# Two layers of four gated mixing branches and a convolved feed-forward

A Trainium2 kernel in raw Bass, and a series of changes to it. Each change is traced through the code, then its result is given.

Each of the two layers normalises `xr`, projects it through weight slabs, runs four branches, merges them under sigmoid gates, projects the result back into `xr`, and then does the same with a gated feed-forward of 11 column blocks. The sync queue streams 68 slabs per layer through the six slots of `wf`, the vector queue splits off each slab's low bf16 part into `wl`, and the tensor queue multiplies in three bf16 passes into eight PSUM banks. The scalar queue applies activations and per-partition scales, and the GPSIMD queue does powers and SBUF products. Order between queues comes from counting semaphores that are never reset: `slab_in`, `low_ready` and `slab_done` for the slabs, `x_new` for additions into `xr`, one `Steps` counter per engine and phase, and `ff_act` and `ff_dve` for the feed-forward. `slab_done` starts at `RING`, and `x_new`, `mg_dve` and `ff_dve` start at `START`, and the wait targets include those offsets.

## The inputs

The reference program's inputs, by name, type and shape:

~~~text
x: float32 [1, 256, 1024]
g_mix: float32 [2, 1024]
w_in: float32 [2, 1024, 6816]
lb_logits: float32 [2, 256]
g_hg_out: float32 [2, 64]
g_q_lat: float32 [2, 256]
w_uq: float32 [2, 256, 384]
g_kv_lat: float32 [2, 128]
w_ukv: float32 [2, 128, 512]
g_qk_q: float32 [2, 96]
g_qk_k: float32 [2, 96]
conv_w: float32 [2, 31, 256]
conv_b: float32 [2, 256]
conv_ln_g: float32 [2, 256]
conv_ln_b: float32 [2, 256]
w_branch: float32 [2, 4, 256, 1024]
w_out: float32 [2, 1024, 1024]
g_ffn: float32 [2, 1024]
w_up: float32 [2, 1024, 5632]
ffn_conv_w: float32 [2, 3, 5632]
ffn_conv_b: float32 [2, 5632]
w_down: float32 [2, 2816, 1024]
~~~

## The kernel

This version passes the check below. Parts that the changes do not touch are left out, as marked.

~~~python
from contextlib import ExitStack
import numpy as np
import concourse.bass as bass
from concourse import mybir
F32 = mybir.dt.float32
BF16 = mybir.dt.bfloat16
ALU = mybir.AluOpType
ACT = mybir.ActivationFunctionType
AX = mybir.AxisListType
P = 128
L = 2
T = 256
D = 1024
KT = D // P
TT = T // P
NH = 4
HD = 64
NOPE, ROPE = 64, 32
QK = NOPE + ROPE
CK = 31
FF = 2816
J = FF // 256
BW = 16
NB = T // BW
EPS = 1e-6
RING = 6
SLAB = 2048
START = 1
AHEAD = 4
PROJ = [(0, 256), (256, 256), (512, 256), (768, 256), (1024, 256), (1280, 160),
        (1440, 256), (1696, 256), (1952, 256), (2208, 256), (2464, 256)]
S_HQ, S_HF, S_HV, S_HG, S_CQ, S_KV, S_CA, S_CG, S_SQ, S_SK, S_SV = range(11)
S_GATE = len(PROJ)
S_BR = S_GATE + 16
S_WO = S_BR + 4
S_FF = S_WO + 4
NSLAB = S_FF + 3 * J
GATE0 = 2720
BRANCH_ORDER = [3, 2, 1, 0]
def slab_v(j):
    return S_FF + 3 * j - 1 if not (isinstance(j, int) and j == 0) else S_FF
def slab_g(j):
    return slab_v(j) + 1
def slab_d(j):
    return S_FF + 3 * j + 4 if not (isinstance(j, int) and j == J - 1) else S_FF + 3 * J - 1
CONST = {}
MIXP = {}
FFP = {}
def columns(table, spec):
    at = 0
    for name, width in spec:
        table[name] = (at, at + width)
        at += width
    return at
NCONST = columns(CONST, [("ident", P), ("headones", P), ("blk8", 8), ("ends", T), ("headmask", 2),
                         ("neg", 384), ("ge", 384), ("lt", 384), ("cos", 32), ("sin", 32),
                         ("one", 1), ("minushalf", 1)])
NMIXP = columns(MIXP, [("g_mix", KT), ("g_hg", 1), ("g_q", 2), ("g_kv", 1), ("g_qk", 2 * QK),
                       ("conv_w", 2 * CK), ("conv_b", 2), ("ln_g", 2), ("ln_b", 2)])
NWU = 2 * NH * QK + NH * 128
NFFP = columns(FFP, [("g_ffn", KT), ("w", 3 * 2 * J * 2), ("b", 2 * J * 2)])
class Steps:
    def __init__(self, book, sem, name, start=0):
        self.sem, self.order, self.start = sem, [], start
        self.known = book.get(name, [])
        book[name] = self.order
    def mark(self, step):
        self.order.append(step)
        return self.sem
    def total(self, l):
        return l * len(self.known) + self.start
    def at(self, l, step):
        if step not in self.known:
            return 1
        return l * len(self.known) + (self.known.index(step) + 1 + self.start)
def program(nc, book, x, slabs, lb_logits, consts, mixp, wup, ffp, out):
    ctx = ExitStack()
    with ctx:
        def sb(name, shape, dt=F32):
            return ctx.enter_context(nc.sbuf_tensor(name, [P] + shape, dt))
        def sem(name):
            return ctx.enter_context(nc.semaphore(name))
        def steps(name, start=0):
            return Steps(book, sem(name), name, start)
        wf = sb("wf", [RING, SLAB])
        wl = sb("wl", [RING, SLAB], BF16)
        wh = wf[:, :, :].bitcast(BF16)[:, :, 1::2]
        xr = sb("xr", [TT, D])
        xn = sb("xn", [TT, D])
        hh = sb("hh", [KT, T], BF16)
        hl = sb("hl", [KT, T], BF16)
        h32 = sb("h32", [2, 2 * T])
        gates = sb("gates", [4, KT, T])
        mgtmp = sb("mgtmp", [2, 2 * T])
        fx = sb("fx", [4112])
        def view(tensor2, at, *dims):
            n = int(np.prod(dims))
            v_ = tensor2[:, at:at + n]
            names = " ".join("abcd"[:len(dims)])
            sizes = {x_: d_ for x_, d_ in zip("abcd", dims)}
            return v_.rearrange(f"p ({names}) -> p {names}", **sizes) if len(dims) > 1 else v_
        g0, g1, g2, g3 = (gates[:, b_, :, :].rearrange("p k t -> p (k t)") for b_ in range(4))
        g23 = gates[:, 2:4, :, :].rearrange("p b k t -> p (b k t)")
# ... lines 104 to 112 left out
        def c_(name):
            return cst[:, CONST[name][0]:CONST[name][1]]
        def m_(name, a=0, n=None):
            lo, hi = MIXP[name]
            return pm[:, lo + a:(hi if n is None else lo + a + n)]
        def f_(name, a=0, n=None):
            lo, hi = FFP[name]
            return pf[:, lo + a:(hi if n is None else lo + a + n)]
# ... lines 121 to 169 left out
        bank = [ctx.enter_context(nc.psum_tensor(f"bank{i}", [P, 512], F32)) for i in range(8)]
        x_in, const_in, logits_in, mixp_in, wu_in, ffp_in = (sem(n) for n in ("x_in", "const_in", "logits_in", "mixp_in", "wu_in", "ffp_in"))
        slab_in = [sem(f"slab_in{i}") for i in range(RING)]
        low_ready = sem("low_ready")
        slab_done = sem("slab_done")
        x_new = sem("x_new")
        setup = sem("setup")
        setup_act = sem("setup_act")
        pool_setup = sem("pool_setup")
        out_done = sem("out_done")
        nm_pe, nm_act, nm_dve, nm_pool = (steps(f"norm_{e}") for e in ("pe", "act", "dve", "pool"))
        hg_pe, hg_act, hg_dve, hg_pool = (steps(f"hgrn_{e}") for e in ("pe", "act", "dve", "pool"))
        la_pe, la_act, la_dve, la_pool = (steps(f"latent_{e}") for e in ("pe", "act", "dve", "pool"))
        cv_pe, cv_act, cv_dve, cv_pool = (steps(f"conv_{e}") for e in ("pe", "act", "dve", "pool"))
        sk_pe, sk_act, sk_dve, sk_pool = (steps(f"stick_{e}") for e in ("pe", "act", "dve", "pool"))
        mg_pe, mg_act, mg_pool = (steps(f"merge_{e}") for e in ("pe", "act", "pool"))
        mg_dve = steps("merge_dve", START)
        ff_act, ff_dve = sem("ffn_act"), sem("ffn_dve")
        FA = ["v0", "v1", "g0", "g1", "silu", "high"]
        FD = ["v0a", "v1a", "v0b", "v1b", "g0a", "g1a", "g0b", "g1b", "mul", "low"]
        def ffa(l, j, step):
            return l * (J * len(FA)) + j * len(FA) + (FA.index(step) + 1)
        def ffd(l, j, step):
            return l * (J * len(FD)) + j * len(FD) + (FD.index(step) + 1 + START)
        def x_at(l, n):
            return l * 8 + (n + START)
        def slab_at(l, n):
            return l * NSLAB + (n + 1)
        def done_at(l, n):
            return l * NSLAB + (n + 1 + RING)
        uses = {}
        last_use = {}
        ring_at = [0]
        def use(name, reader, label, banks=6, where=None):
            b = where if where is not None else ring_at[0] % banks
            if where is None:
                ring_at[0] += 1
            uses[name] = (b, last_use.get(b))
            last_use[b] = (reader, label)
        for kp in range(4):
            use(f"n1{kp}", nm_act, f"1s{kp}1")
# ... lines 211 to 214 left out
        def after(n, *names):
            pieces.setdefault(n, []).extend(names)
# ... lines 217 to 251 left out
        for i in range(4):
            for r in range(4):
                use(f"br{i}{r}", mg_dve, f"m{i}{r}")
        for a in range(4):
            uses[f"wo{a}"] = (4 + a, last_use.get(4 + a))
# ... lines 257 to 259 left out
        def bank_of(name):
            return bank[uses[name][0]]
        def wait_bank(eng, l, name):
            before = uses[name][1]
            if before is not None:
                eng.wait_ge(before[0].sem, before[0].at(l, before[1]))
        def blocks(ap2):
            return ap2.rearrange("p c (b w) -> p (c b) w", w=BW)
        def tap_of(j, half, c, tap):
            lo = FFP["w"][0] + (half * 2 + c) * 3 + tap
            return pf[:, lo + j * 12:lo + j * 12 + 1] if isinstance(j, int) else pf[:, bass.ds(j * 12 + lo, 1)]
        def bias_of(j, half, c):
            lo = FFP["b"][0] + half * 2 + c
            return pf[:, lo + j * 4:lo + j * 4 + 1] if isinstance(j, int) else pf[:, bass.ds(j * 4 + lo, 1)]
        block = ctx.enter_context(nc.Block())
        @block.sync
        def _(sp):
            sp.dma_start(xr[:, :, :], x.rearrange("(t p) d -> p t d", p=P)).then_inc(x_in, 16)
            sp.dma_start(cst[:, :], consts).then_inc(const_in, 16)
            sp.dma_start(lbx[:, 0, :], lb_logits).then_inc(logits_in, 16)
            with sp.Fori(0, L) as l:
                sp.wait_ge(mg_dve.sem, mg_dve.total(l))
                sp.dma_start(pm[:, :], mixp[l, :, :]).then_inc(mixp_in, 16)
                sp.dma_start(wu, wup[l, :, :]).then_inc(wu_in, 16)
                def load(n, slot, first=False):
                    sp.dma_start(wf[:, slot, :], slabs[l, n, :, :]).then_inc(slab_in[slot], 16)
                for n in range(2, RING):
                    sp.wait_ge(slab_done, done_at(l, last_in_slot(n) - NSLAB))
                    load(n, n)
                sp.wait_ge(slab_done, done_at(l, -1))
                load(1, 1)
                load(0, 0)
                for n in range(RING, S_FF + 5):
                    sp.wait_ge(slab_done, done_at(l, n - RING))
                    load(n, n % RING)
                    if n == 11:
                        sp.wait_ge(ff_dve, l * (J * len(FD)) + START)
                        sp.dma_start(pf[:, :], ffp[l, :, :]).then_inc(ffp_in, 16)
                with sp.Fori(0, 4) as i:
                    for m in range(6):
                        n = i * 6 + (S_FF + 5 + m)
                        sp.wait_ge(slab_done, done_at(l, i * 6 + (S_FF + 5 + m - RING)))
                        load(n, (S_FF + 5 + m) % RING)
                for n in range(S_FF + 29, NSLAB):
                    sp.wait_ge(slab_done, done_at(l, n - RING))
                    load(n, n % RING)
            sp.wait_ge(x_new, 8 * L + START)
            sp.dma_start(out.rearrange("(t p) d -> p t d", p=P), xr[:, :, :]).then_inc(out_done, 16)
            sp.wait_ge(out_done, 16)
        @block.tensor
        def _(pe):
            pe.sem_inc(slab_done, RING)
            pe.wait_ge(const_in, 16)
            pe.wait_ge(pool_setup, 1)
            def mm3(o_, wt_h, wt_l, a_h, a_l, first, last, stationary_weight):
                passes = ((wt_h, a_h), (wt_h, a_l), (wt_l, a_h))
                for i_, (w_, a_) in enumerate(passes):
                    lt, rh = (w_, a_) if stationary_weight else (a_, w_)
                    ins = nc.tensor.matmul(o_, lt, rh, start=first and i_ == 0, stop=last and i_ == 2)
                return ins
            def mm(o_, lt, rh, first=True, last=True):
                return nc.tensor.matmul(o_, lt, rh, start=first, stop=last)
            def tr(o_, in_, n=P):
                return nc.tensor.transpose(o_, in_, ident)
            def norm(l, w):
                for kp in range(4):
                    if kp == 0:
                        pe.wait_ge(nm_dve.sem, nm_dve.at(l, f"{w}xn1"))
                    wait_bank(pe, l, f"n{w}{kp}")
                    b = bank_of(f"n{w}{kp}")
                    for c in range(2):
                        for t in range(TT):
                            ins = tr(b[:, c * T + t * P:c * T + t * P + P], xn[:, t, (2 * kp + c) * P:(2 * kp + c + 1) * P])
                    ins.then_inc(nm_pe.mark(f"{w}T{kp}"), 1)
            def column_slab(b, slot, chunks=2):
                for c in range(chunks):
                    for kt in range(KT):
                        a = kt * 256 + c * P
                        ins = mm3(b[:, c * T:(c + 1) * T], wh[:, slot, a:a + P], wl[:, slot, a:a + P],
                                  hh[:, kt, :], hl[:, kt, :], kt == 0, kt == KT - 1, True)
                return ins
            def token_columns(b, slot, off, width, at):
                for t in range(TT):
                    for kt in range(KT):
                        a = kt * 256 + off
                        ins = mm3(b[:, at + t * width:at + (t + 1) * width], wh[:, slot, a:a + width],
                                  wl[:, slot, a:a + width], hh[:, kt, t * P:(t + 1) * P],
                                  hl[:, kt, t * P:(t + 1) * P], kt == 0, kt == KT - 1, False)
                return ins
            def row_slab(slot, ah, al, first, last):
                for t in range(TT):
                    for n in range(2):
                        for kt in range(2):
                            a = kt * D + n * 512
                            ins = mm3(bank[4 + 2 * t + n][:, :], wh[:, slot, a:a + 512], wl[:, slot, a:a + 512],
                                      ah[:, kt, t * P:(t + 1) * P], al[:, kt, t * P:(t + 1) * P],
                                      first and kt == 0, last and kt == 1, False)
                return ins
            with pe.Fori(0, L) as l:
# ... lines 359 to 476 left out
                for n in range(S_BR):
                    if n == 0:
                        pe.wait_ge(nm_dve.sem, nm_dve.at(l, "1lo3"))
                    pe.wait_ge(low_ready, slab_at(l, n))
                    wait_bank(pe, l, f"slab{n}")
                    b, slot = bank_of(f"slab{n}"), n % RING
# ... lines 483 to 487 left out
                    else:
                        ins = column_slab(b, slot)
                    ins.then_inc(slab_done, 1)
                    for name in pieces.get(n, []):
                        piece(name)
                ready = {3: (sk_dve, "lo"), 2: (cv_dve, "lo"), 1: (la_dve, "lo"), 0: (hg_dve, "lo")}
                for i, br in enumerate(BRANCH_ORDER):
                    n = S_BR + i
                    slot = n % RING
                    pe.wait_ge(low_ready, slab_at(l, n))
                    pe.wait_ge(ready[br][0].sem, ready[br][0].at(l, ready[br][1]))
                    for r in range(4):
# ... lines 500 to 506 left out
                        if r < 3:
                            ins.then_inc(mg_pe.mark(f"br{i}{r}"), 1)
                        else:
                            ins.then_inc(slab_done, 1)
                for a in range(4):
                    wait_bank(pe, l, f"wo{a}")
                for s_ in range(4):
                    n = S_WO + s_
                    pe.wait_ge(low_ready, slab_at(l, n))
                    pe.wait_ge(mg_dve.sem, mg_dve.at(l, f"lo{s_}"))
                    row_slab(n % RING, mh[:, 2 * s_:2 * s_ + 2, :], ml[:, 2 * s_:2 * s_ + 2, :],
                             s_ == 0, s_ == 3).then_inc(slab_done, 1)
                norm(l, 2)
                def up_step(j, jp, slot_v, slot_g):
                    for half, n, slot in ((0, slab_v(j), slot_v), (1, slab_g(j), slot_g)):
                        pe.wait_ge(low_ready, slab_at(l, n))
                        if not isinstance(j, int) or j >= 2:
                            pe.wait_ge(ff_dve, ffd(l, j - 2, "v1b" if half == 0 else "g1b"))
                        column_slab(bank[2 * jp + half], slot).then_inc(slab_done, 1)
                def down_step(j, jp, slot, first, last):
                    pe.wait_ge(low_ready, slab_at(l, slab_d(j)))
                    pe.wait_ge(ff_dve, ffd(l, j, "low"))
                    row_slab(slot, gh[:, jp], gl[:, jp], first, last).then_inc(slab_done, 1)
                pe.wait_ge(nm_dve.sem, nm_dve.at(l, "2lo3"))
                up_step(0, 0, slab_v(0) % RING, slab_g(0) % RING)
                up_step(1, 1, slab_v(1) % RING, slab_g(1) % RING)
                pe.wait_ge(x_new, x_at(l, 4))
                down_step(0, 0, slab_d(0) % RING, True, False)
                with pe.Fori(0, (J - 3) // 2) as i:
                    up_step(i * 2 + 2, 0, slab_v(2) % RING, slab_g(2) % RING)
                    down_step(i * 2 + 1, 1, slab_d(1) % RING, False, False)
                    up_step(i * 2 + 3, 1, slab_v(3) % RING, slab_g(3) % RING)
                    down_step(i * 2 + 2, 0, slab_d(2) % RING, False, False)
                up_step(J - 1, 0, slab_v(J - 1) % RING, slab_g(J - 1) % RING)
                down_step(J - 2, 1, slab_d(J - 2) % RING, False, False)
                down_step(J - 1, 0, slab_d(J - 1) % RING, False, True)
        @block.scalar
        def _(act):
            act.wait_ge(setup, 3)
            nc.scalar.activation(lbx[:, 3, :], lbx[:, 2, :], ACT.Exp).then_inc(setup_act, 1)
            def norm(l, w):
                act.wait_ge(x_new, x_at(l, 0 if w == 1 else 4))
                for t in range(TT):
                    nc.scalar.activation(xn[:, t, :], xr[:, t, :], ACT.Square, accum_out=ss[:, t:t + 1]).then_inc(nm_act.mark(f"{w}sq{t}"), 1)
                for kp in range(4):
                    act.wait_ge(nm_pe.sem, nm_pe.at(l, f"{w}T{kp}"))
                    if kp >= 2:
                        act.wait_ge(nm_dve.sem, nm_dve.at(l, f"{w}lo{kp - 2}"))
                    for c in range(2):
                        g = m_("g_mix", 2 * kp + c, 1) if w == 1 else f_("g_ffn", 2 * kp + c, 1)
                        nc.scalar.activation(h32[:, kp % 2, c * T:(c + 1) * T], bank_of(f"n{w}{kp}")[:, c * T:(c + 1) * T],
                                             ACT.Copy, scale=g).then_inc(nm_act.mark(f"{w}s{kp}{c}"), 1)
            with act.Fori(0, L) as l:
                act.wait_ge(mixp_in, l * 16 + 16)
                norm(l, 1)
                def task(name):
                    b = bank_of(name) if name in uses else None
# ... lines 564 to 621 left out
                        for c in range(2):
                            nc.scalar.activation(csig[:, c, :], b[:, c * T:(c + 1) * T], ACT.Sigmoid, scale=m_("ln_g", c, 1), bias=m_("ln_b", c, 1)).then_inc(cv_act.mark(f"sig{c}"), 1)
                    elif name == "cvy":
                        act.wait_ge(cv_pool.sem, cv_pool.at(l, "y"))
                        nc.scalar.activation(yh[:, 2, :, :].rearrange("p c t -> p (c t)"), y32[2], ACT.Copy).then_inc(cv_act.mark("hi"), 1)
                    else:
                        raise ValueError(name)
                tasks = {7: ["lat_q0", "lat_q1", "lat_kv0", "lat_kv1"], 8: ["kdT", "vT"],
                         14: ["z0", "z1", "z2", "z3"], 15: ["qkT0", "qkT1", "qkT2", "qkT3"],
                         17: ["exps"], 18: ["wT0", "wT1", "wT2", "wT3"], 20: ["skv", "osq"],
                         21: ["pT0", "pT1", "pT2", "pT3"], 22: ["lnB", "lav"], 24: ["cvy"], 25: ["hgy"]}
                def whole(ap2):
                    return ap2[:, :, :].rearrange("p c t -> p (c t)")
                for n in range(S_BR):
                    b = bank_of(f"slab{n}")
                    act.wait_ge(slab_done, done_at(l, n))
                    if n == S_HQ:
                        nc.scalar.activation(whole(q), b[:, :], ACT.Sigmoid).then_inc(hg_act.mark("sig_q"), 1)
                    elif n == S_HF:
                        nc.scalar.activation(whole(f), b[:, :], ACT.Sigmoid).then_inc(hg_act.mark("sf"), 1)
                        nc.scalar.activation(whole(k), b[:, :], ACT.Sigmoid, scale=-1.0).then_inc(hg_act.mark("smf"), 1)
                    elif n == S_HV:
                        nc.scalar.activation(whole(v), b[:, :], ACT.Copy).then_inc(hg_act.mark("v"), 1)
                    elif n == S_HG:
                        nc.scalar.activation(whole(gg), b[:, :], ACT.Sigmoid).then_inc(hg_act.mark("sig_g"), 1)
                    elif n == S_CQ:
                        nc.scalar.activation(whole(cqs), b[:, :], ACT.Square).then_inc(la_act.mark("cqs"), 1)
                        for c in range(2):
                            nc.scalar.activation(cqg[:, c, :], b[:, c * T:(c + 1) * T], ACT.Copy, scale=m_("g_q", c, 1)).then_inc(la_act.mark(f"cqg{c}"), 1)
                    elif n == S_KV:
                        nc.scalar.activation(kvs, b[:, 0:T], ACT.Square).then_inc(la_act.mark("kvs"), 1)
# ... lines 653 to 664 left out
                    else:
                        g = n - S_GATE
                        nc.scalar.activation(gates[:, g // 4, 2 * (g % 4):2 * (g % 4) + 2, :].rearrange("p c t -> p (c t)"), b[:, :],
                                             ACT.Sigmoid).then_inc(mg_act.mark(f"gate{g}"), 1)
                    for name in tasks.get(n, []):
                        task(name)
                for r in range(4):
                    act.wait_ge(mg_pool.sem, mg_pool.at(l, f"a3{r}"))
                    nc.scalar.activation(mh[:, 2 * r:2 * r + 2, :].rearrange("p c t -> p (c t)"),
                                         mg[:, 2 * r:2 * r + 2, :].rearrange("p c t -> p (c t)"), ACT.Copy).then_inc(mg_act.mark(f"hi{r}"), 1)
                act.wait_ge(ffp_in, l * 16 + 16)
                norm(l, 2)
                def ff_step(j, jp):
                    for half, (u, n) in enumerate(((u_v, slab_v(j)), (u_g, slab_g(j)))):
                        act.wait_ge(slab_done, done_at(l, n))
                        if half == 0 and (not isinstance(j, int) or j >= 2):
                            act.wait_ge(ff_dve, ffd(l, j - 2, "low"))
                        for c in range(2):
                            tap, bias = tap_of(j, half, c, 2), bias_of(j, half, c)
                            nc.scalar.activation(u[:, jp, c, :], bank[2 * jp + half][:, c * T:(c + 1) * T], ACT.Identity,
                                                 scale=tap, bias=bias).then_inc(ff_act, 1)
                    act.wait_ge(ff_dve, ffd(l, j, "g1b"))
                    nc.scalar.activation(u_g[:, jp, :, :].rearrange("p c t -> p (c t)"), u_g[:, jp, :, :].rearrange("p c t -> p (c t)"), ACT.Silu).then_inc(ff_act, 1)
                    act.wait_ge(ff_dve, ffd(l, j, "mul"))
                    if not isinstance(j, int) or j >= 2:
                        act.wait_ge(slab_done, done_at(l, slab_d(j - 2)))
                    nc.scalar.activation(gh[:, jp, :, :].rearrange("p c t -> p (c t)"), u_v[:, jp, :, :].rearrange("p c t -> p (c t)"), ACT.Copy).then_inc(ff_act, 1)
                ff_step(0, 0)
                ff_step(1, 1)
                with act.Fori(0, (J - 3) // 2) as i:
                    ff_step(i * 2 + 2, 0)
                    ff_step(i * 2 + 3, 1)
                ff_step(J - 1, 0)
        @block.vector
        def _(dve):
            dve.wait_ge(x_in, 16)
            dve.sem_inc(x_new, START)
            dve.sem_inc(mg_dve.sem, START)
            dve.sem_inc(ff_dve, START)
            dve.wait_ge(logits_in, 16)
            l0, l1 = lbx[:, 0, 0:2], lbx[:, 0, 2:4]
            nc.vector.tensor_tensor(lbx[:, 1, 0:2], l0, l1, ALU.max).then_inc(setup, 1)
            dve.wait_ge(setup, 1)
            nc.vector.tensor_tensor(lbx[:, 2, 0:2], l0, lbx[:, 1, 0:2], ALU.subtract).then_inc(setup, 1)
            nc.vector.tensor_tensor(lbx[:, 2, 2:4], l1, lbx[:, 1, 0:2], ALU.subtract).then_inc(setup, 1)
            dve.wait_ge(setup_act, 1)
            e0, e1 = lbx[:, 3, 0:2], lbx[:, 3, 2:4]
            nc.vector.tensor_tensor(lbx[:, 4, 0:2], e0, e1, ALU.add).then_inc(setup, 1)
            dve.wait_ge(setup, 4)
            nc.vector.reciprocal(lbx[:, 5, 0:2], lbx[:, 4, 0:2]).then_inc(setup, 1)
            dve.wait_ge(setup, 5)
            nc.vector.tensor_tensor(lbx[:, 6, 0:2], e0, lbx[:, 5, 0:2], ALU.mult).then_inc(setup, 1)
            nc.vector.tensor_tensor(lbx[:, 6, 2:4], e1, lbx[:, 5, 0:2], ALU.mult).then_inc(setup, 1)
            dve.wait_ge(setup, 7)
# ... lines 719 to 727 left out
            def TTo(out_, a, b, op):
                return nc.vector.tensor_tensor(out_, a, b, op)
            def STT(out_, a, s_, b, op0=ALU.mult, op1=ALU.add):
                return nc.vector.scalar_tensor_tensor(out=out_, in0=a, scalar=s_, in1=b, op0=op0, op1=op1)
            def own(s_, l, step):
                dve.wait_ge(s_.sem, s_.at(l, step))
            def whole(ap2):
                return ap2[:, :, :].rearrange("p c t -> p (c t)")
            with dve.Fori(0, L) as l:
                def split_at(n, slot, uses_before):
                    dve.wait_ge(slab_in[slot], l * (16 * PER_SLOT[slot]) + (16 * (uses_before + 1)))
                    nc.vector.tensor_tensor(wl[:, slot, :], wf[:, slot, :], wh[:, slot, :], ALU.subtract).then_inc(low_ready, 1)
                def split(n):
                    split_at(n, n % RING, n // RING)
                def norm(l, w, extra):
                    for t in range(TT):
                        dve.wait_ge(nm_act.sem, nm_act.at(l, f"{w}sq{t}"))
                    nc.vector.tensor_scalar(ms, ss, 1.0 / D, EPS, ALU.mult, ALU.add).then_inc(nm_dve.mark(f"{w}ms"), 1)
                    for e in extra[:1]:
                        split(e)
                    dve.wait_ge(nm_pool.sem, nm_pool.at(l, f"{w}rs"))
                    for t in range(TT):
                        nc.vector.tensor_scalar(xn[:, t, :], xr[:, t, :], rs[:, t:t + 1], None, ALU.mult).then_inc(nm_dve.mark(f"{w}xn{t}"), 1)
                    for e in extra[1:]:
                        split(e)
                    for kp in range(4):
                        dve.wait_ge(nm_act.sem, nm_act.at(l, f"{w}s{kp}1"))
                        a = hh[:, 2 * kp:2 * kp + 2, :].rearrange("p c t -> p (c t)")
                        nc.vector.tensor_copy(a, h32[:, kp % 2, :]).then_inc(nm_dve.mark(f"{w}hi{kp}"), 1)
                        own(nm_dve, l, f"{w}hi{kp}")
                        nc.vector.tensor_tensor(hl[:, 2 * kp:2 * kp + 2, :].rearrange("p c t -> p (c t)"), h32[:, kp % 2, :], a,
                                                ALU.subtract).then_inc(nm_dve.mark(f"{w}lo{kp}"), 1)
                def low_of(y, s_, act_s, i_):
                    dve.wait_ge(act_s.sem, act_s.at(l, "hi"))
                    nc.vector.tensor_tensor(yl[:, i_, :, :].rearrange("p c t -> p (c t)"), y32[i_],
                                            yh[:, i_, :, :].rearrange("p c t -> p (c t)"), ALU.subtract).then_inc(s_.mark("lo"), 1)
# ... lines 764 to 908 left out
                TAPS = {f"taps{i}": (4 * i, min(4, CK - 4 * i)) for i in range(8)}
                tasks = {0: ["q"], 1: ["f"], 3: ["gg"]}
                def put(n, *names):
                    tasks.setdefault(n, []).extend(names)
# ... lines 913 to 939 left out
                for i, br in enumerate(BRANCH_ORDER):
                    split(S_BR + i + AHEAD)
                    for r in range(4):
                        if r < 3:
                            dve.wait_ge(mg_pe.sem, mg_pe.at(l, f"br{i}{r}"))
                        else:
                            dve.wait_ge(slab_done, done_at(l, S_BR + i))
                        gt = gates[:, br, 2 * r:2 * r + 2, :].rearrange("p c t -> p (c t)")
                        bk = bank_of(f"br{i}{r}")[:, :]
                        if i == 0:
                            dst = mg[:, 2 * r:2 * r + 2, :].rearrange("p c t -> p (c t)")
                        else:
                            dst = mgtmp[:, r % 2, :]
                            if i > 1 or r >= 2:
                                a_, b_ = (i, r - 2) if r >= 2 else (i - 1, r + 2)
                                dve.wait_ge(mg_pool.sem, mg_pool.at(l, f"a{a_}{b_}"))
                        if i == 0:
                            dve.wait_ge(mg_act.sem, mg_act.at(l, "gate15"))
                        TTo(dst, bk, gt, ALU.mult).then_inc(mg_dve.mark(f"m{i}{r}"), 1)
                for r in range(4):
                    dve.wait_ge(mg_act.sem, mg_act.at(l, f"hi{r}"))
                    sl = slice(2 * r, 2 * r + 2)
                    TTo(ml[:, sl, :].rearrange("p c t -> p (c t)"), mg[:, sl, :].rearrange("p c t -> p (c t)"),
                        mh[:, sl, :].rearrange("p c t -> p (c t)"), ALU.subtract).then_inc(mg_dve.mark(f"lo{r}"), 1)
                def renew(l, n, what):
                    dve.wait_ge(slab_done, done_at(l, n))
                    for t in range(TT):
                        for e in range(2):
                            xs = xr[:, t, e * 512:(e + 1) * 512]
                            TTo(xs, xs, bank[4 + 2 * t + e][:, :], ALU.add).then_inc(x_new, 1)
                renew(l, S_WO + 3, "w_out")
                norm(l, 2, [S_FF])
                def ff_step(j, jp):
                    for half, (u, nm) in enumerate(((u_v, "v"), (u_g, "g"))):
                        bk = bank[2 * jp + half]
                        for sh in (1, 2):
                            for c in range(2):
                                if sh == 1:
                                    if c == 0:
                                        dve.wait_ge(ff_act, ffa(l, j, f"{nm}1"))
                                else:
                                    dve.wait_ge(ff_dve, ffd(l, j, f"{nm}{c}a"))
                                STT(u[:, jp, c, sh:T], bk[:, c * T:(c + 1) * T - sh], tap_of(j, half, c, 2 - sh), u[:, jp, c, sh:T]).then_inc(ff_dve, 1)
                    uvf = u_v[:, jp, :, :].rearrange("p c t -> p (c t)")
                    dve.wait_ge(ff_act, ffa(l, j, "silu"))
                    dve.wait_ge(ff_dve, ffd(l, j, "g1b"))
                    TTo(uvf, u_g[:, jp, :, :].rearrange("p c t -> p (c t)"), uvf, ALU.mult).then_inc(ff_dve, 1)
                    dve.wait_ge(ff_act, ffa(l, j, "high"))
                    TTo(gl[:, jp, :, :].rearrange("p c t -> p (c t)"), uvf, gh[:, jp, :, :].rearrange("p c t -> p (c t)"),
                        ALU.subtract).then_inc(ff_dve, 1)
                for n in range(S_FF + 1, S_FF + 5):
                    split(n)
# ... lines 992 to 1006 left out
        @block.gpsimd
        def _(pool):
            nc.gpsimd.memset(cu[:, :, 0:CK - 1], 0.0).then_inc(pool_setup, 1)
            pool.wait_ge(const_in, 16)
            def power(out_, in_, n):
                mh_ = c_("minushalf")
                return nc.gpsimd.tensor_tensor(out_, in_, mh_.to_broadcast([P, n]) if n > 1 else mh_, ALU.pow)
            def TTo(out_, a, b, op):
                return nc.gpsimd.tensor_tensor(out_, a, b, op)
            def whole(ap2):
                return ap2[:, :, :].rearrange("p c t -> p (c t)")
            def own(s_, l, step):
                pool.wait_ge(s_.sem, s_.at(l, step))
            with pool.Fori(0, L) as l:
                def rsqrt_norm(w):
                    pool.wait_ge(nm_dve.sem, nm_dve.at(l, f"{w}ms"))
                    power(rs, ms, 2).then_inc(nm_pool.mark(f"{w}rs"), 1)
                def lag(d):
# ... lines 1025 to 1034 left out
                    if d >= 2:
                        pool.wait_ge(hg_pe.sem, hg_pe.at(l, f"lag{d - 2}"))
                    src = qb if d == 0 else wb
                    TTo(plag[:, d % 2, 0:n].rearrange("p (b w) -> p b w", w=w_), src[:, :, d:BW], kb[:, :, 0:w_],
                        ALU.mult).then_inc(hg_pool.mark(f"p{d}"), 1)
                rsqrt_norm(1)
                nc.gpsimd.memset(view(g0, 0, 1536), 0.0).then_inc(hg_pool.mark("zero"), 1)
                pool.wait_ge(hg_dve.sem, hg_dve.at(l, "suf1"))
                TTo(whole(kd), whole(k), whole(kd), ALU.mult).then_inc(hg_pool.mark("kd"), 1)
                lag(0)
                lag(1)
                lag(2)
                lag(3)
                pool.wait_ge(la_act.sem, la_act.at(l, "kr"))
                qk4 = qk[:, :, :].rearrange("p (a t h) c -> p a t h c", a=2, t=TT)
                pool.wait_ge(la_dve.sem, la_dve.at(l, "lat_ms1"))
                power(lat_rs, lat_ms, 4).then_inc(la_pool.mark("lat_rs"), 1)
                pool.wait_ge(cv_act.sem, cv_act.at(l, "sg"))
                TTo(cu[:, :, CK - 1:], ca[:, :, :], sg_c[:, :, :], ALU.mult).then_inc(cv_pool.mark("u"), 1)
                for t in range(TT):
                    nc.gpsimd.tensor_copy(qk4[:, 1, t, :, NOPE:QK], kr[:, t:t + 1, :].to_broadcast([P, NH, ROPE])).then_inc(la_pool.mark(f"kr{t}"), 1)
                pool.wait_ge(la_act.sem, la_act.at(l, "vm1"))
                own(la_pool, l, "kr1")
                TTo(whole(qksq), whole(qk), whole(qk), ALU.mult).then_inc(la_pool.mark("qksq"), 1)
                lag(4)
                lag(5)
                pool.wait_ge(la_dve.sem, la_dve.at(l, "qk_ms"))
                power(qk_rs[:, :], qk_ms[:, :], 16).then_inc(la_pool.mark("qk_rs"), 1)
                own(la_pool, l, "qk_rs")
# ... lines 1064 to 1083 left out
                lag(10)
                pool.wait_ge(sk_act.sem, sk_act.at(l, "omb3"))
                lag(11)
                nc.gpsimd.memset(incl[:, NH * 384:NH * 384 + 1], 1.0).then_inc(sk_pool.mark("end"), 1)
                own(sk_pool, l, "end")
                pool.wait_ge(sk_dve.sem, sk_dve.at(l, "scan3"))
                TTo(whole(beta), whole(beta), incl[:, 1:NH * 384 + 1], ALU.mult).then_inc(sk_pool.mark("w1"), 1)
                own(sk_pool, l, "w1")
                TTo(beta[:, :, :], beta[:, :, :], c_("lt").unsqueeze(1).to_broadcast([P, NH, 384]), ALU.mult).then_inc(sk_pool.mark("w2"), 1)
                for d in range(12, BW):
                    lag(d)
                pool.wait_ge(la_dve.sem, la_dve.at(l, "rden"))
                TTo(pr[:, :, 0:P], pr[:, :, 0:P], rden[:, 0:4].unsqueeze(2).to_broadcast([P, NH, P]), ALU.mult).then_inc(la_pool.mark("pn0"), 1)
                TTo(pr[:, :, P:384], pr[:, :, P:384], rden[:, 4:8].unsqueeze(2).to_broadcast([P, NH, T]), ALU.mult).then_inc(la_pool.mark("pn1"), 1)
                pool.wait_ge(cv_dve.sem, cv_dve.at(l, "ln_ms"))
                power(ln_rs, ln_ms, 2).then_inc(cv_pool.mark("ln_rs"), 1)
                pool.wait_ge(hg_dve.sem, hg_dve.at(l, "o_ms"))
                power(o_rs, o_rs, 2 * T).then_inc(hg_pool.mark("o_rs"), 1)
                own(hg_pool, l, "o_rs")
                TTo(osq, whole(o), o_rs, ALU.mult).then_inc(hg_pool.mark("on"), 1)
                pool.wait_ge(cv_act.sem, cv_act.at(l, "sig1"))
                TTo(y32[2], whole(cz), whole(csig), ALU.mult).then_inc(cv_pool.mark("y"), 1)
                for i in range(1, 4):
                    for r in range(4):
                        pool.wait_ge(mg_dve.sem, mg_dve.at(l, f"m{i}{r}"))
                        if i >= 2:
                            own(mg_pool, l, f"a{i - 1}{r}")
                        d_ = mg[:, 2 * r:2 * r + 2, :].rearrange("p c t -> p (c t)")
                        TTo(d_, d_, mgtmp[:, r % 2, :], ALU.add).then_inc(mg_pool.mark(f"a{i}{r}"), 1)
                rsqrt_norm(2)
def last_in_slot(slot):
    return max(n for n in range(NSLAB) if n % RING == slot)
PER_SLOT = [sum(1 for n in range(NSLAB) if n % RING == s) for s in range(RING)]
# ... lines 1117 to 1119 left out
    def put(name, a):
        c[:, CONST[name][0]:CONST[name][1]] = a
# ... lines 1122 to 1142 left out
    def cols(w, c0, n):
        s = np.zeros((P, KT, 256), np.float32)
        s[:, :, :n] = w[:, c0:c0 + n].reshape(KT, P, n).transpose(1, 0, 2)
        return s.reshape(P, SLAB)
    def rows(w, r0):
        return w[r0:r0 + 256].reshape(2, P, D).transpose(1, 0, 2).reshape(P, SLAB)
# ... lines 1149 to 1161 left out
    def per_tile(v, n):
        return v.reshape(n, P).T
# ... lines 1164 to 1167 left out
        def put(name, v):
            mp[l, :, MIXP[name][0]:MIXP[name][1]] = v
# ... lines 1170 to 1179 left out
        def putf(name, v):
            fp[l, :, FFP[name][0]:FFP[name][1]] = v
# ... lines 1182 to 1187 left out
def build(arrays, book):
    import concourse.bacc as bacc
    nc = bacc.Bacc("TRN2", target_bir_lowering=False, num_devices=1)
    args = [nc.dram_tensor(f"in_{n}", v.shape, mybir.dt.from_np(v.dtype), kind="ExternalInput").ap() for n, v in arrays.items()]
    args.append(nc.dram_tensor("out_0", (T, D), F32, kind="ExternalOutput").ap())
    program(nc, book, *args)
    return nc
def kernel(**inputs):
    from concourse.bass_utils import run_bass_kernel_spmd
    arrays = lay_out({n: np.asarray(v) for n, v in inputs.items()})
    book = {}
    build(arrays, book)
    nc = build(arrays, dict(book))
    r = run_bass_kernel_spmd(nc, [{f"in_{n}": v for n, v in arrays.items()}], core_ids=[0])
    return r.results[0]["out_0"].reshape(1, T, D)
~~~

## The check

Each version is built for the chip and then run in the instruction-level simulator with its race detector on. The run must end, and the outputs must be finite and agree with the reference within bounds. A version can fail by a data race (a PSUM bank conflict among them), a semaphore race, a deadlock, NaN or inf, wrong values, a read of memory that it has not written, or a refusal by the build. The simulator fills memory that was never written with NaN and refuses most reads of bytes that still belong to an earlier tile.

## Change 1, to the kernel above

~~~diff
--- before.py
+++ after.py
@@ -25,7 +25,6 @@
 EPS = 1e-6
 RING = 6
 SLAB = 2048
-START = 1
 AHEAD = 4
 PROJ = [(0, 256), (256, 256), (512, 256), (768, 256), (1024, 256), (1280, 160),
         (1440, 256), (1696, 256), (1952, 256), (2208, 256), (2464, 256)]
@@ -60,19 +59,19 @@
 NWU = 2 * NH * QK + NH * 128
 NFFP = columns(FFP, [("g_ffn", KT), ("w", 3 * 2 * J * 2), ("b", 2 * J * 2)])
 class Steps:
-    def __init__(self, book, sem, name, start=0):
-        self.sem, self.order, self.start = sem, [], start
+    def __init__(self, book, sem, name):
+        self.sem, self.order = sem, []
         self.known = book.get(name, [])
         book[name] = self.order
     def mark(self, step):
         self.order.append(step)
         return self.sem
     def total(self, l):
-        return l * len(self.known) + self.start
+        return l * len(self.known)
     def at(self, l, step):
         if step not in self.known:
             return 1
-        return l * len(self.known) + (self.known.index(step) + 1 + self.start)
+        return l * len(self.known) + self.known.index(step) + 1
 def program(nc, book, x, slabs, lb_logits, consts, mixp, wup, ffp, out):
     ctx = ExitStack()
     with ctx:
@@ -80,8 +79,8 @@
             return ctx.enter_context(nc.sbuf_tensor(name, [P] + shape, dt))
         def sem(name):
             return ctx.enter_context(nc.semaphore(name))
-        def steps(name, start=0):
-            return Steps(book, sem(name), name, start)
+        def steps(name):
+            return Steps(book, sem(name), name)
         wf = sb("wf", [RING, SLAB])
         wl = sb("wl", [RING, SLAB], BF16)
         wh = wf[:, :, :].bitcast(BF16)[:, :, 1::2]
@@ -182,17 +181,14 @@
         la_pe, la_act, la_dve, la_pool = (steps(f"latent_{e}") for e in ("pe", "act", "dve", "pool"))
         cv_pe, cv_act, cv_dve, cv_pool = (steps(f"conv_{e}") for e in ("pe", "act", "dve", "pool"))
         sk_pe, sk_act, sk_dve, sk_pool = (steps(f"stick_{e}") for e in ("pe", "act", "dve", "pool"))
-        mg_pe, mg_act, mg_pool = (steps(f"merge_{e}") for e in ("pe", "act", "pool"))
-        mg_dve = steps("merge_dve", START)
+        mg_pe, mg_act, mg_dve, mg_pool = (steps(f"merge_{e}") for e in ("pe", "act", "dve", "pool"))
         ff_act, ff_dve = sem("ffn_act"), sem("ffn_dve")
         FA = ["v0", "v1", "g0", "g1", "silu", "high"]
         FD = ["v0a", "v1a", "v0b", "v1b", "g0a", "g1a", "g0b", "g1b", "mul", "low"]
         def ffa(l, j, step):
             return l * (J * len(FA)) + j * len(FA) + (FA.index(step) + 1)
         def ffd(l, j, step):
-            return l * (J * len(FD)) + j * len(FD) + (FD.index(step) + 1 + START)
-        def x_at(l, n):
-            return l * 8 + (n + START)
+            return l * (J * len(FD)) + j * len(FD) + (FD.index(step) + 1)
         def slab_at(l, n):
             return l * NSLAB + (n + 1)
         def done_at(l, n):
@@ -293,7 +289,7 @@
                     sp.wait_ge(slab_done, done_at(l, n - RING))
                     load(n, n % RING)
                     if n == 11:
-                        sp.wait_ge(ff_dve, l * (J * len(FD)) + START)
+                        sp.wait_ge(ff_dve, l * (J * len(FD)))
                         sp.dma_start(pf[:, :], ffp[l, :, :]).then_inc(ffp_in, 16)
                 with sp.Fori(0, 4) as i:
                     for m in range(6):
@@ -303,7 +299,7 @@
                 for n in range(S_FF + 29, NSLAB):
                     sp.wait_ge(slab_done, done_at(l, n - RING))
                     load(n, n % RING)
-            sp.wait_ge(x_new, 8 * L + START)
+            sp.wait_ge(x_new, 8 * L)
             sp.dma_start(out.rearrange("(t p) d -> p t d", p=P), xr[:, :, :]).then_inc(out_done, 16)
             sp.wait_ge(out_done, 16)
         @block.tensor
@@ -530,7 +526,7 @@
                 pe.wait_ge(nm_dve.sem, nm_dve.at(l, "2lo3"))
                 up_step(0, 0, slab_v(0) % RING, slab_g(0) % RING)
                 up_step(1, 1, slab_v(1) % RING, slab_g(1) % RING)
-                pe.wait_ge(x_new, x_at(l, 4))
+                pe.wait_ge(x_new, l * 8 + 4)
                 down_step(0, 0, slab_d(0) % RING, True, False)
                 with pe.Fori(0, (J - 3) // 2) as i:
                     up_step(i * 2 + 2, 0, slab_v(2) % RING, slab_g(2) % RING)
@@ -544,8 +540,9 @@
         def _(act):
             act.wait_ge(setup, 3)
             nc.scalar.activation(lbx[:, 3, :], lbx[:, 2, :], ACT.Exp).then_inc(setup_act, 1)
+            act.wait_ge(x_in, 16)
             def norm(l, w):
-                act.wait_ge(x_new, x_at(l, 0 if w == 1 else 4))
+                act.wait_ge(x_new, l * 8 + (0 if w == 1 else 4))
                 for t in range(TT):
                     nc.scalar.activation(xn[:, t, :], xr[:, t, :], ACT.Square, accum_out=ss[:, t:t + 1]).then_inc(nm_act.mark(f"{w}sq{t}"), 1)
                 for kp in range(4):
@@ -697,10 +694,6 @@
                 ff_step(J - 1, 0)
         @block.vector
         def _(dve):
-            dve.wait_ge(x_in, 16)
-            dve.sem_inc(x_new, START)
-            dve.sem_inc(mg_dve.sem, START)
-            dve.sem_inc(ff_dve, START)
             dve.wait_ge(logits_in, 16)
             l0, l1 = lbx[:, 0, 0:2], lbx[:, 0, 2:4]
             nc.vector.tensor_tensor(lbx[:, 1, 0:2], l0, l1, ALU.max).then_inc(setup, 1)
~~~

The change removes `START` and its initial increments on `x_new`, `mg_dve` and `ff_dve`, lowers their wait targets to match, and moves the `x_in` wait from the vector queue to the scalar queue. Two things are to be checked: whether every vector access to `xr` is ordered after the `x_in` load, and whether every wait on the three semaphores names the count that its guarded step reaches.

The vector queue touches `xr` in `norm` and `renew`. `norm` reads it for `xn` after waiting on `nm_act` for `{w}sq{t}`; those squares are issued by the scalar queue behind `act.wait_ge(x_in, 16)`. `renew` waits on `slab_done` for slab `S_WO + 3`; the tensor queue starts slab 0 only after `nm_dve` reaches `1lo3`, which follows the scalar copy `1s31`, again behind the `x_in` wait. Both accesses are therefore ordered after the load.

`x_new` now starts at 0, and its targets are `l * 8`, `l * 8 + 4` and `8 * L` = 16, each one lower than before. `total` and `at` each lose the 1 that `mg_dve` lost. `ffd` loses it too, over 10 increments per block and 11 blocks, 110 per layer. Count and target fall together, so every wait passes after the same increments. In layer 0 the sync queue's targets for `mg_dve` and `ff_dve` are 0: its first loads of `pm`, `wu` and `pf` overwrite nothing in use. The scalar target of 0 on `x_new` is covered by the `x_in` wait.

Verdict: it passes the check.

Result: the version passed the check.

## Change 2, to the kernel above

~~~diff
--- before.py
+++ after.py
@@ -68,11 +68,11 @@
         self.order.append(step)
         return self.sem
     def total(self, l):
-        return l * len(self.known) + self.start
+        return l * len(self.known)
     def at(self, l, step):
         if step not in self.known:
             return 1
-        return l * len(self.known) + (self.known.index(step) + 1 + self.start)
+        return l * len(self.known) + self.known.index(step) + 1
 def program(nc, book, x, slabs, lb_logits, consts, mixp, wup, ffp, out):
     ctx = ExitStack()
     with ctx:
@@ -298,17 +298,16 @@
                 with sp.Fori(0, 4) as i:
                     for m in range(6):
                         n = i * 6 + (S_FF + 5 + m)
-                        sp.wait_ge(slab_done, done_at(l, i * 6 + (S_FF + 5 + m - RING)))
+                        sp.wait_ge(slab_done, slab_at(l, i * 6 + (S_FF + 5 + m - RING)))
                         load(n, (S_FF + 5 + m) % RING)
                 for n in range(S_FF + 29, NSLAB):
-                    sp.wait_ge(slab_done, done_at(l, n - RING))
+                    sp.wait_ge(slab_done, slab_at(l, n - RING))
                     load(n, n % RING)
-            sp.wait_ge(x_new, 8 * L + START)
+            sp.wait_ge(x_new, 8 * L)
             sp.dma_start(out.rearrange("(t p) d -> p t d", p=P), xr[:, :, :]).then_inc(out_done, 16)
             sp.wait_ge(out_done, 16)
         @block.tensor
         def _(pe):
-            pe.sem_inc(slab_done, RING)
             pe.wait_ge(const_in, 16)
             pe.wait_ge(pool_setup, 1)
             def mm3(o_, wt_h, wt_l, a_h, a_l, first, last, stationary_weight):
@@ -530,7 +529,7 @@
                 pe.wait_ge(nm_dve.sem, nm_dve.at(l, "2lo3"))
                 up_step(0, 0, slab_v(0) % RING, slab_g(0) % RING)
                 up_step(1, 1, slab_v(1) % RING, slab_g(1) % RING)
-                pe.wait_ge(x_new, x_at(l, 4))
+                pe.wait_ge(x_new, l * 8 + 4)
                 down_step(0, 0, slab_d(0) % RING, True, False)
                 with pe.Fori(0, (J - 3) // 2) as i:
                     up_step(i * 2 + 2, 0, slab_v(2) % RING, slab_g(2) % RING)
@@ -544,8 +543,9 @@
         def _(act):
             act.wait_ge(setup, 3)
             nc.scalar.activation(lbx[:, 3, :], lbx[:, 2, :], ACT.Exp).then_inc(setup_act, 1)
+            act.wait_ge(x_in, 16)
             def norm(l, w):
-                act.wait_ge(x_new, x_at(l, 0 if w == 1 else 4))
+                act.wait_ge(x_new, l * 8 + (0 if w == 1 else 4))
                 for t in range(TT):
                     nc.scalar.activation(xn[:, t, :], xr[:, t, :], ACT.Square, accum_out=ss[:, t:t + 1]).then_inc(nm_act.mark(f"{w}sq{t}"), 1)
                 for kp in range(4):
@@ -634,7 +634,7 @@
                     return ap2[:, :, :].rearrange("p c t -> p (c t)")
                 for n in range(S_BR):
                     b = bank_of(f"slab{n}")
-                    act.wait_ge(slab_done, done_at(l, n))
+                    act.wait_ge(slab_done, slab_at(l, n))
                     if n == S_HQ:
                         nc.scalar.activation(whole(q), b[:, :], ACT.Sigmoid).then_inc(hg_act.mark("sig_q"), 1)
                     elif n == S_HF:
~~~

The change removes the initial `RING` increment of `slab_done`, lowers some `slab_done`, `x_new` and `Steps` targets, and adds an `x_in` wait on the scalar queue. Two things are to be checked: whether each remaining `done_at` target can be reached by `slab_done` without that increment, and whether the lowered `x_new` and `mg_dve` targets agree with the `START` increments on the vector queue.

`slab_done` now starts at 0, but `done_at` still adds `RING` = 6, and the ring-filling waits still use it. `NSLAB` is 68 and `last_in_slot(2)` is 62, so the sync queue's first slab wait is `done_at(0, -6)` = -6 + 1 + 6 = 1. Slots 3, 4 and 5 ask for 2, 3 and 4, and slots 1 and 0 for 6.

The circle closes at once. The sync queue holds every `load` until `slab_done` is 1. That increment comes from slab 0 on the tensor queue, which needs `low_ready` at 1. `low_ready` rises only in `split_at`, after `slab_in[slot]` reaches 16. `slab_in` rises only through `load`. The vector queue therefore parks at slab 0's `slab_in[0]`, and the tensor and scalar queues stop behind it.

The second place is faulty too. The vector queue still adds `START` to `x_new` and `mg_dve`, while the lowered targets omit it, so a wait for 4 on `x_new` passes after three additions. That wait and the lowered waits on `mg_dve` steps stand behind slab work that never starts, so the deadlock comes first.

Verdict: it deadlocks.

Result: the version deadlocked.

~~~text
DeadlockException: Deadlock detected!
simulate(): machine quiescent with 43 timeline(s) still parked — deadlock:
  core 0 I-3636: parked on SemWait { wait: SyncWait { sync_type: semaphore, id: 119, ant_name: Some("norm_pe"), wait_mode: sem_ge_reg, wait_value: None, wait_reg: Some("Activation_tmp_3633") }, receive_overhead_ns: 8 }
  core 0 I-3637: parked on DeviceAcquire { device: Engine { engine: Activation, component: WAIT_STAGE }, role: OTHER, parts: DeviceParts { mask: 65535, mode: 0 } }
  core 0 I-3639: parked on DeviceAcquire { device: Engine { engine: Activation, component: WAIT_STAGE }, role: OTHER, parts: DeviceParts { mask: 65535, mode: 0 } }
[cut]
~~~

## Change 3, to the kernel above

~~~diff
--- before.py
+++ after.py
@@ -530,7 +530,7 @@
                 pe.wait_ge(nm_dve.sem, nm_dve.at(l, "2lo3"))
                 up_step(0, 0, slab_v(0) % RING, slab_g(0) % RING)
                 up_step(1, 1, slab_v(1) % RING, slab_g(1) % RING)
-                pe.wait_ge(x_new, x_at(l, 4))
+                pe.wait_ge(x_new, l * 8 + 4)
                 down_step(0, 0, slab_d(0) % RING, True, False)
                 with pe.Fori(0, (J - 3) // 2) as i:
                     up_step(i * 2 + 2, 0, slab_v(2) % RING, slab_g(2) % RING)
~~~

The change lowers the tensor queue's `x_new` target before the first `down_step` from `x_at(l, 4)` to `l * 8 + 4`. Two things are to be checked: whether the last `renew` read of `bank[7]` is complete before `down_step` overwrites that bank, and whether the earlier wait on `nm_dve` for `2lo3` orders the tensor queue after all four `renew` additions.

`renew` issues four additions, which read `bank[4]`, `bank[5]`, `bank[6]` and `bank[7]` in that order, and each adds 1 to `x_new`. With `START` = 1 the counter goes from 1 to 5 in layer 0. The lowered target `l * 8 + 4` is 4, reached after the third addition, so this wait alone leaves the read of `bank[7]` unordered with `down_step`, whose `row_slab` writes banks 4 to 7. The Trainium skill's page on PSUM says that the hardware does not arbitrate two engines on one bank, so another line must order them.

That line is `pe.wait_ge(nm_dve.sem, nm_dve.at(l, "2lo3"))`, earlier on the same queue. The scalar queue's second `norm` still waits for `x_at(l, 4)`, which is 5 in layer 0 and covers all four additions. Only then does it issue the squares `2sq0` and `2sq1`. The vector queue waits on both before `2ms`, and `2lo3` comes later still, after `2s31`. Each link is a completion increment, so the tensor queue passes `2lo3` only after `bank[7]` has been read. The `up_step` calls in between write only banks 0 to 3.

Verdict: it passes the check.

Result: the version passed the check.
